# A change to a kernel

A Trainium2 kernel in Tile for eight cores. Each change is traced through the code before it is run; then its result is given, and at the end why.

## The inputs

From the reference program:

~~~python
D_MODEL = 1024
BATCH = 1
SEQ = 128
DEPTH = 2
DEC_BATCH = 1
DEC_SEQ = 128
PAST_LEN = 128
GRID_W = 64
N_MIXERS = 2
N_RET_LAYERS = (DEPTH + 1) // 2
N_CONV_LAYERS = DEPTH // 2
RET_HEADS = 4
RET_DK = D_MODEL // RET_HEADS
RET_DV = 2 * D_MODEL // RET_HEADS
RET_CHUNK = 64
ROPE_BASE = 10000.0
CONV_WIDTH = 3
N_EXPERTS = 64
TOP_K = 6
N_GROUPS = 8
TOPK_GROUPS = 4
EXPERT_FF = 256
SHARED_FF = 256
ROUTED_SCALE = 2.5
MOE_BLOCK = 128
LN_EPS = 1e-5
DEEPNORM_ALPHA = (2.0 * DEPTH) ** 0.25
DEEPNORM_BETA = (8.0 * DEPTH) ** -0.25
kernel_name = 'hybrid_retention_shortconv_moe_dit_step'
F32 = jnp.float32
_drawn_inputs = setup_float32
def setup_float32(seed: int = 0) -> dict:
    key = jax.random.key(0)
    ks = jax.random.split(key, 24)
    D = D_MODEL
    nrm = jax.random.normal
    gamma0 = 1.0 - 2.0 ** (-5.0 - np.arange(RET_HEADS, dtype=np.float32))
    logit0 = jnp.asarray(np.log(gamma0 / (1.0 - gamma0)), dtype=F32)
    return {
        'x_prompt': nrm(ks[0], (BATCH, SEQ, D), F32),
        'x_sample': nrm(ks[1], (DEC_BATCH, DEC_SEQ, D), F32),
        'state_ret': 0.5 * nrm(ks[2], (DEC_BATCH, N_RET_LAYERS, 2, RET_HEADS, RET_DK, RET_DV), F32),
        'c': nrm(ks[3], (DEC_BATCH, D), F32),
        'c_ctx': nrm(ks[4], (D,), F32),
        'ada_w': 0.5 * D ** -0.5 * nrm(ks[5], (DEPTH, D, 6 * D), F32),
        'ada_b': 0.02 * nrm(ks[6], (DEPTH, 6 * D), F32),
        'ln_g': 1.0 + 0.02 * nrm(ks[7], (DEPTH, 2, D), F32),
        'ln_b': 0.02 * nrm(ks[8], (DEPTH, 2, D), F32),
        'ret_w_in': D ** -0.5 * nrm(ks[9], (N_RET_LAYERS, D, 6 * D), F32),
        'ret_w_out': DEEPNORM_BETA * (2 * D) ** -0.5 * nrm(ks[10], (N_RET_LAYERS, 2 * D, D), F32),
        'ret_decay': logit0[None, None, :] + 0.1 * nrm(ks[11], (N_RET_LAYERS, 2, RET_HEADS), F32),
        'conv_w_in': D ** -0.5 * nrm(ks[12], (N_CONV_LAYERS, D, 3 * D), F32),
        'conv_w': CONV_WIDTH ** -0.5 * nrm(ks[13], (N_CONV_LAYERS, CONV_WIDTH, D), F32),
        'conv_w_out': DEEPNORM_BETA * D ** -0.5 * nrm(ks[14], (N_CONV_LAYERS, D, D), F32),
        'moe_router': D ** -0.5 * nrm(ks[15], (DEPTH, D, N_EXPERTS), F32),
        'moe_bias': 0.01 * nrm(ks[16], (DEPTH, N_EXPERTS), F32),
        'moe_w_gate': D ** -0.5 * nrm(ks[17], (DEPTH, N_EXPERTS, D, EXPERT_FF), F32),
        'moe_w_up': D ** -0.5 * nrm(ks[18], (DEPTH, N_EXPERTS, D, EXPERT_FF), F32),
        'moe_w_down': DEEPNORM_BETA * EXPERT_FF ** -0.5 * nrm(ks[19], (DEPTH, N_EXPERTS, EXPERT_FF, D), F32),
        'shared_w_gate': D ** -0.5 * nrm(ks[20], (DEPTH, D, SHARED_FF), F32),
        'shared_w_up': D ** -0.5 * nrm(ks[21], (DEPTH, D, SHARED_FF), F32),
        'shared_w_down': DEEPNORM_BETA * SHARED_FF ** -0.5 * nrm(ks[22], (DEPTH, SHARED_FF, D), F32),
    }
def setup_float32(seed=0):
    import zlib
    import numpy as np
    out = dict(_drawn_inputs(seed))
    spreads = {}
    factors = {}
    for name, (base, spread) in spreads.items():
        noise = np.random.default_rng([zlib.crc32(name.encode()), seed]).standard_normal(out[name].shape)
        drawn = base * np.exp(spread * noise) if base else spread * noise
        out[name] = __import__('jax').numpy.asarray(drawn.astype(out[name].dtype))
    for name, factor in factors.items():
        out[name] = (out[name] * factor).astype(out[name].dtype)
    return out
def setup_inputs():
    return {k: jnp.asarray(v).astype(jnp.bfloat16) for k, v in setup_float32(0).items()}
~~~

## The kernel

This version passes the check below.

~~~python
import numpy as np
import ml_dtypes
from concourse import bass, mybir
F32 = mybir.dt.float32
BF = mybir.dt.bfloat16
AF = mybir.ActivationFunctionType
OP = mybir.AluOpType
G8 = [list(range(8))]
ALPHA = (2.0 * 2) ** 0.25
EPS = 1e-5
CAP = 64
WINDOW = 3
NSLOT = 10
W8 = ("core_a", "core_b", "hbm")
W4 = ("core_a", "core_b")
def input_shard_spec():
    return {
        "state_ret": (None, None, None, W4, None, None),
        "ada_w": (None, None, W8),
        "ada_b": (None, W8),
        "ret_w_out": (None, W4, None),
        "ret_decay": (None, None, W4),
        "conv_w": (None, None, W8),
        "conv_w_out": (None, W8, None),
        "moe_w_gate": (None, W8, None, None),
        "moe_w_up": (None, W8, None, None),
        "moe_w_down": (None, W8, None, None),
        "shared_w_gate": (None, None, W8),
        "shared_w_up": (None, None, W8),
        "shared_w_down": (None, W8, None),
    }
def _consts():
    p = np.arange(128)
    f = np.arange(128)
    eye = np.eye(128)
    tri = (p[:, None] <= f[None, :]).astype(np.float32)
    ones = np.ones((128, 128))
    selr = np.zeros((128, 2, 32))
    for s in range(2):
        for q in range(128):
            selr[q, s, (q % 16) * 2 + s] = 1
    selt = np.zeros((128, 32))
    for q in range(128):
        selt[q, (q % 16) * 2 + (q // 16) % 2] = 1
    selc = np.zeros((128, 32))
    for u in range(32):
        selc[u % 2, u] = 1
    mm = (p[:, None] % 32 == f[None, :] % 32) / 1024.0
    e1 = np.maximum(f[None, :] - p[:, None], 0)
    e2 = np.maximum(p[:, None] - f[None, :], 0)
    n1 = np.broadcast_to(f[None, :] + 1, (128, 128))
    n2 = np.broadcast_to(128 - f[None, :], (128, 128))
    kd = np.stack([127 - p, p], 1)
    iota = np.broadcast_to(np.arange(1, CAP + 1)[None, :], (128, CAP))
    ip = (ones + eye) / 16.0
    ee = np.concatenate([e1, n1, kd[:, 0:1], e2, n2, kd[:, 1:2]], 1)
    cb = np.concatenate([eye, tri, ones, selr.reshape(128, 64), selt, selc], 1)
    cb2 = np.concatenate([ip, iota, ee], 1)
    sm = np.broadcast_to(np.array([0, EPS, 0, -0.5])[None, :], (128, 4))
    cf = np.concatenate([mm, sm], 1).astype(np.float32)
    half = 64
    fr = (10000.0 ** (-np.arange(half, dtype=np.float32) / half)).astype(np.float32)
    n = np.arange(128)
    row, col = (n // 64).astype(np.float32), (n % 64).astype(np.float32)
    cs, sn = [], []
    for pos in (row, col):
        a = (pos[:, None] * fr[None, :]).astype(np.float32)
        cs += [np.cos(a), np.cos(a)]
        sn += [-np.sin(a), np.sin(a)]
    cos, sin = np.concatenate(cs, 1), np.concatenate(sn, 1)
    tf, tb, tl = [], [], []
    for c in range(8):
        s = c % 2
        if s:
            t = np.concatenate([cos, sin, np.ones((128, 1))], 1)
        else:
            t = np.concatenate([np.ones((128, 256)), np.zeros((128, 257))], 1)
        tf.append(t)
        so = np.zeros((128, 2, 32))
        for z in range(2):
            for t in range(16):
                so[16 * c + t, z, 2 * t + z] = 1
        tb.append(np.concatenate([eye * (1 - s), eye * s, so.reshape(128, 64)], 1))
        tl.append(np.broadcast_to(np.array([1.0 - s, s])[None, :], (128, 2)))
    b = ml_dtypes.bfloat16
    return (cb.astype(b), cb2.astype(b), cf, np.stack(tf).astype(np.float32), np.stack(tb).astype(b), np.stack(tl).astype(np.float32))
def kernel(tc, ins, outs):
    nc = tc.nc
    V, S, T, P = nc.vector, nc.scalar, nc.tensor, nc.gpsimd
    cb_np, cb2_np, cf_np, tf_np, tb_np, tl_np = _consts()
    d_cb = nc.inline_tensor(cb_np, name="cbt")
    d_cb2 = nc.inline_tensor(cb2_np, name="cb2t")
    d_cf = nc.inline_tensor(cf_np, name="cft")
    d_tf = nc.inline_tensor(tf_np, name="tft")
    d_tb = nc.inline_tensor(tb_np, name="tbt")
    d_tl = nc.inline_tensor(tl_np, name="tlt")
    with (
        tc.manual_schedule(engines={mybir.EngineType.SP, mybir.EngineType.PE, mybir.EngineType.DVE, mybir.EngineType.Activation}),
        tc.sbuf_pool(name="cst", bufs=1) as cst,
        tc.sbuf_pool(name="wx", bufs=1) as wx,
        tc.sbuf_pool(name="com", bufs=1) as com,
        tc.sbuf_pool(name="tmp", bufs=2) as tmp,
        tc.psum_pool(name="ps", bufs=4) as psp,
        tc.psum_pool(name="yp", bufs=1) as ypp,
    ):
        ra_cm = tc.sbuf_pool(name="ra", bufs=1)
        ra = ra_cm.__enter__()
        act = ra
        pid = nc.sync.partition_id()
        hsy = pid // 2
        pida = nc.scalar.partition_id()
        def ps(shape, dt=F32):
            return psp.tile(shape, dt, name="ps", tag="ps")
        inflight = []
        def ld(out, in_, eng=None):
            i = (eng or nc.sync).dma_start(out=out, in_=in_)
            if eng is None:
                if len(inflight) >= WINDOW:
                    tc.add_manual_dep(i.ins, inflight[-WINDOW].name,
                                      mybir.DependencyInfo(mybir.DependencyClass.Sync, mybir.DependencyReason.DATA),
                                      reason="dma window")
                inflight.append(i.ins)
        def slot(nm):
            return wx.tile([128, 6144], BF, name=nm, tag="ew", bufs=NSLOT)
        adaw = {}
        def load_ada(l, pieces):
            adaw[l] = slot(f"adaw{l}")[:].rearrange("p (k n) -> p k n", k=8)
            w = 8 // pieces
            for hh in range(pieces):
                ld(adaw[l][:, w * hh:w * hh + w, :],
                   ins["ada_w"][l, 128 * w * hh:128 * w * (hh + 1), :].rearrange("(k p) n -> p k n", p=128))
        cb = cst.tile([128, cb_np.shape[1]], BF, name="cb")
        cb2 = ra.tile([128, cb2_np.shape[1]], BF, name="cb2")
        cf = cst.tile([128, cf_np.shape[1]], F32, name="cf")
        tf = ra.tile([128, tf_np.shape[2]], F32, name="tf")
        tb = cst.tile([128, tb_np.shape[2]], BF, name="tb")
        crow = cst.tile([16, 128], BF, name="crow")
        brow = cst.tile([12, 128], BF, name="brow")
        tl = cst.tile([128, 2], F32, name="tl")
        dec = cst.tile([128, 2], BF, name="dec")
        iotat = cst.tile([128, CAP], BF, name="iotat")
        ld(crow[0:8, :], ins["c_ctx"][:].rearrange("(k p) -> k p", p=128), S)
        ld(crow[8:16, :], ins["c"][0, :].rearrange("(k p) -> k p", p=128), S)
        ld(cb[:], d_cb[:, :], S)
        ld(tb[:], d_tb[bass.ds(pida, 1), :, :].rearrange("o p f -> (o p) f"), S)
        ld(brow[:], ins["ada_b"][:, :].rearrange("l (j p) -> (l j) p", p=128), S)
        ld(tl[:], d_tl[bass.ds(pida, 1), :, :].rearrange("o p f -> (o p) f"), S)
        ld(dec[:], ins["ret_decay"][0, :, :].rearrange("d o -> o d").to_broadcast([128, 2]), S)
        load_ada(0, 4)
        xs = act.tile([128, 2, 1024], BF, name="xs")
        ld(xs[:, 0, :], ins["x_prompt"][0, :, :])
        ld(xs[:, 1, :], ins["x_sample"][0, :, :])
        ld(cb2[:], d_cb2[:, :])
        ident = cb[:, 0:128]
        tri = cb[:, 128:256]
        ones = cb[:, 256:384]
        selr = cb[:, 384:448]
        selt = cb[:, 448:480]
        mm = cf[:, 0:128]
        eps3 = cf[:, 128:131]
        nhalf = cf[:, 131:132]
        ipt = cb2[:, 0:128]
        o = 128 + CAP
        ee = [cb2[:, o + 257 * d:o + 257 * (d + 1)] for d in range(2)]
        win = [slot(f"win{i}")[:].rearrange("p (k n) -> p k n", k=4) for i in range(2)]
        wsrc = ins["ret_w_in"][0, :, :].rearrange("(k p) n -> p k n", p=128)
        def load_win(o_, base, w):
            for i in range(2):
                ld(win[i][:, :, o_:o_ + w], wsrc[:, 4 * i:4 * i + 4, bass.ds(hsy * w + base, w)])
        lng = cst.tile([128, 4, 256], BF, name="lng")
        lnb = cst.tile([128, 4, 256], BF, name="lnb")
        rw = cst.tile([128, 2, 8, 64], BF, name="rw")
        rbias = cst.tile([32, 2, 64], BF, name="rbias")
        shgu = cst.tile([128, 2, 8, 64], BF, name="shgu")
        shd = cst.tile([32, 2, 1024], BF, name="shd")
        cw3 = cst.tile([3, 128], BF, name="cw3")
        small = []
        for (t, nm) in ((lng, "ln_g"), (lnb, "ln_b")):
            src = ins[nm][:, :, :].rearrange("i j (q f) -> q (i j) f", q=4)
            for q in range(4):
                small.append((t[32 * q:32 * q + 32], src[q:q + 1].to_broadcast([32, 4, 256])))
        small.append((rbias[:], ins["moe_bias"][:, :].unsqueeze(0).to_broadcast([32, 2, 64])))
        for l in range(2):
            small.append((rw[:, l], ins["moe_router"][l, :, :].rearrange("(k p) e -> p k e", p=128)))
            small.append((shgu[:, l, :, 0:32], ins["shared_w_gate"][l, :, :].rearrange("(k p) e -> p k e", p=128)))
            small.append((shgu[:, l, :, 32:64], ins["shared_w_up"][l, :, :].rearrange("(k p) e -> p k e", p=128)))
            small.append((shd[:, l], ins["shared_w_down"][l, :, :]))
            if l == 0:
                small.append((cw3[:], ins["conv_w"][0, :, :]))
        small.reverse()
        def ld_small():
            if small:
                o_, i_ = small.pop()
                nc.sync.dma_start(out=o_, in_=i_)
        load_win(0, 0, 256)
        load_win(256, 1024, 256)
        ld(tf[:], d_tf[bass.ds(pid, 1), :, :].rearrange("o p f -> (o p) f"))
        ld(cf[:], d_cf[:, :])
        load_win(512, 2048, 512)
        wos = slot("wos")
        s0 = wos[:, 4096:6144].rearrange("p (d k v) -> p d k v", d=2, k=2)
        ld(s0, ins["state_ret"][0, 0, :, 0, :, :].rearrange("d (k p) v -> p d k v", p=128))
        load_win(1024, 4096, 512)
        wout = wos[:, 0:4096].rearrange("p (k n) -> p k n", k=4)
        for z in range(2):
            ld(wout[:, 2 * z:2 * z + 2], ins["ret_w_out"][0, 256 * z:256 * z + 256, :].rearrange("(k p) n -> p k n", p=128))
            ld_small()
        expw = {}
        def load_expert(l, e):
            t = slot(f"ew{l}_{e}")
            g = t[:, 0:2048].rearrange("p (k f) -> p k f", k=8)
            u = t[:, 2048:4096].rearrange("p (k f) -> p k f", k=8)
            d = t[:, 4096:6144].rearrange("p (k f) -> p k f", k=2)
            ld(g, ins["moe_w_gate"][l, e, :, :].rearrange("(k p) f -> p k f", p=128))
            ld_small()
            ld(u, ins["moe_w_up"][l, e, :, :].rearrange("(k p) f -> p k f", p=128))
            ld_small()
            ld(d, ins["moe_w_down"][l, e, :, :].rearrange("(k p) f -> p k f", p=128))
            ld_small()
            expw[l, e] = (g, u, d)
        def bcast(out_ap, in_ap, **pat):
            with tc.collective(replica_groups=G8, shared_outs=[out_ap], sems=1) as cc:
                (r,) = cc.sems
                inc = cc.remote_dma_broadcast_einops(out_ap, in_ap, remote_sem=r, **pat)
                cc.wait_inc(r, inc, acquire=[out_ap])
        csil = cst.tile([16, 128], BF, name="csil")
        S.activation(csil[:], crow[:], AF.Silu)
        ct_ps = ps([128, 16], BF)
        T.transpose(ct_ps[:], csil[:], ident[0:16, 0:16])
        condT = cst.tile([128, 2, 8], BF, name="condT")
        V.tensor_copy(condT[:].rearrange("p a b -> p (a b)"), ct_ps[:])
        V.tensor_copy(iotat[:], cb2[:, 128:128 + CAP])
        gam = cst.tile([128, 2], F32, name="gam")
        V.tensor_scalar(gam[:], dec[:], -40.0, None, OP.max)
        S.activation(gam[:], gam[:], AF.Exp, scale=-1.0)
        S.activation(gam[:], gam[:], AF.Ln, bias=1.0)
        V.tensor_scalar(gam[:], gam[:], -1.0, None, OP.mult)
        pw = act.tile([128, 2, 257], F32, name="pw")
        for d in range(2):
            S.activation(pw[:, d, :], ee[d], AF.Exp, scale=gam[:, d:d + 1])
        bt_ps = ps([128, 12], BF)
        T.transpose(bt_ps[:], brow[:], ident[0:12, 0:12])
        biasT = cst.tile([128, 2, 6], F32, name="biasT")
        V.tensor_copy(biasT[:].rearrange("p l j -> p (l j)"), bt_ps[:])
        def ada(l):
            pa = ps([128, 6, 2])
            for k in range(8):
                for j in range(6):
                    T.matmul(pa[:, j, :], adaw[l][:, k, 128 * j:128 * j + 128], condT[:, :, k], start=(k == 0 and j == 0), stop=(k == 7 and j == 5))
            mine = com.tile([128, 6, 2], F32, name="adam")
            V.tensor_tensor(mine[:], pa[:], biasT[:, l, :].unsqueeze(2).to_broadcast([128, 6, 2]), OP.add)
            full = cst.tile([128, 48, 2], F32, name=f"adaf{l}")
            bcast(full[:].rearrange("p (r j) c -> p r (j c)", r=8), mine[:].rearrange("p j c -> p (j c)"), repeat="R p f -> S p R f")
            return full
        mods0 = ada(0)
        for e in range(4):
            load_expert(0, e)
        load_ada(1, 2)
        for e in range(4, 8):
            load_expert(0, e)
        csl = slot("conv")
        cwin = csl[:, 0:3072].rearrange("p (k n) -> p k n", k=8)
        cwout = csl[:, 3072:4096]
        csrc = ins["conv_w_in"][0, :, :].rearrange("(k p) n -> p k n", p=128)
        for b_ in range(3):
            ld(cwin[:, :, 128 * b_:128 * b_ + 128], csrc[:, :, bass.ds(pid * 128 + 1024 * b_, 128)])
        ld(cwout, ins["conv_w_out"][0, :, :])
        xt = [ps([128, 4, 128]) for _ in range(2)]
        for k in range(8):
            for s in range(2):
                T.matmul(xt[k // 4][:, k % 4, :], xs[:, s, 128 * k:128 * k + 128], tb[:, 128 * s:128 * s + 128], start=(s == 0), stop=(s == 1))
        modA = cst.tile([128, 16], F32, name="modA")
        V.tensor_scalar(modA[:], mods0[:, 0:16, 0], tl[:, 0:1], None, OP.mult)
        modT = cst.tile([128, 16], F32, name="modT")
        V.scalar_tensor_tensor(modT[:], mods0[:, 0:16, 1], tl[:, 1:2], modA[:], OP.mult, OP.add)
        V.tensor_scalar(modT[:, 8:16], modT[:, 8:16], 1.0, None, OP.add)
        hT = act.tile([128, 8, 128], BF, name="hT0")
        for k in range(8):
            if k % 2:
                V.tensor_scalar(hT[:, k, :], xt[k // 4][:, k % 4, :], modT[:, 8 + k:9 + k], modT[:, k:k + 1], OP.mult, OP.add)
            else:
                S.activation(hT[:, k, :], xt[k // 4][:, k % 4, :], AF.Identity, bias=modT[:, k:k + 1], scale=modT[:, 8 + k:9 + k])
        dd = act.tile([128, 128], F32, name="dd")
        V.tensor_tensor(dd[:], pw[:, 0, 0:128], pw[:, 1, 0:128], OP.mult)
        V.tensor_tensor(dd[:], dd[:], ipt, OP.mult)
        qd = act.tile([128, 2, 128], F32, name="qd")
        V.tensor_scalar(qd[:], pw[:, :, 128:256], tf[:, 512:513], None, OP.mult)
        kd = act.tile([128, 2], F32, name="kd")
        V.tensor_scalar(kd[:], pw[:, :, 256], 1.0 / 16.0, None, OP.mult)
        def proj(o_):
            pt = ps([128, 512])
            for k in range(8):
                T.matmul(pt[:], hT[:, k, :], win[k // 4][:, k % 4, o_:o_ + 512], start=(k == 0), stop=(k == 7))
            return pt
        qk_ps = proj(0)
        v_ps = proj(512)
        cos, sin = tf[:, 0:256], tf[:, 256:512]
        t1 = act.tile([128, 2, 256], F32, name="t1")
        t2 = act.tile([128, 2, 2, 2, 64], F32, name="t2")
        qv = qk_ps[:].rearrange("p (a f) -> p a f", a=2)
        V.tensor_tensor(t1[:], qv, cos.unsqueeze(1).to_broadcast([128, 2, 256]), OP.mult)
        q5 = qk_ps[:].rearrange("p (a h x c) -> p a h x c", a=2, h=2, x=2)
        s5 = sin.rearrange("p (h x c) -> p h x c", h=2, x=2)
        for x in range(2):
            V.tensor_tensor(t2[:, :, :, x, :], q5[:, :, :, 1 - x, :], s5[:, :, x, :].unsqueeze(1).to_broadcast([128, 2, 2, 64]), OP.mult)
        qr = act.tile([128, 512], BF, name="qr")
        V.tensor_tensor(qr[:], t1[:].rearrange("p a f -> p (a f)"), t2[:].rearrange("p a h x c -> p (a h x c)"), OP.add)
        vb = act.tile([128, 512], BF, name="vb")
        S.activation(vb[:], v_ps[:], AF.Copy)
        tq = ps([128, 4, 128], BF)
        for j in range(4):
            T.transpose(tq[:, j, :], qr[:, 128 * j:128 * j + 128], ident)
        qT = act.tile([128, 4, 128], BF, name="qT")
        V.tensor_copy(qT[:], tq[:])
        qx = act.tile([128, 2, 2, 128], BF, name="qx")
        for d in range(2):
            V.tensor_tensor(qx[:, d], qT[:, 0:2, :], qd[:, d, :].unsqueeze(1).to_broadcast([128, 2, 128]), OP.mult)
        sc = ps([128, 128])
        for j in range(2):
            T.matmul(sc[:], qT[:, 2 + j, :], qT[:, j, :], start=(j == 0), stop=(j == 1))
        pb = act.tile([128, 128], BF, name="pb")
        V.tensor_tensor(pb[:], sc[:], dd[:], OP.mult)
        o_ps = ps([128, 512])
        T.matmul(o_ps[:], pb[:], vb[:], start=True, stop=False)
        for d in range(2):
            for j in range(2):
                T.matmul(o_ps[:], qx[:, d, j, :], s0[:, d, j, :], start=False, stop=(d == 1 and j == 1))
        g_ps = proj(1024)
        gs = act.tile([128, 512], BF, name="gs")
        S.activation(gs[:], g_ps[:], AF.Silu)
        bs = act.tile([128, 6], F32, name="bs")
        V.bn_stats(bs[:], o_ps[:])
        ag = act.tile([128, 2], F32, name="ag")
        V.bn_aggr(ag[:], bs[:])
        rs = act.tile([128, 1], F32, name="rs")
        V.tensor_scalar(rs[:], ag[:, 1:2], EPS, None, OP.add)
        P.tensor_tensor(rs[:], rs[:], nhalf, OP.pow)
        on = act.tile([128, 512], F32, name="on")
        V.tensor_scalar(on[:], o_ps[:], ag[:, 0:1], rs[:], OP.subtract, OP.mult)
        go = act.tile([128, 512], BF, name="go")
        V.tensor_tensor(go[:], on[:], gs[:], OP.mult)
        tg = ps([128, 4, 128], BF)
        for j in range(4):
            T.transpose(tg[:, j, :], go[:, 128 * j:128 * j + 128], ident)
        gT = act.tile([128, 4, 128], BF, name="gT")
        S.activation(gT[:], tg[:], AF.Copy)
        yr = [ps([128, 512]) for _ in range(2)]
        for n in range(2):
            for j in range(4):
                T.matmul(yr[n][:], gT[:, j, :], wout[:, j, 512 * n:512 * n + 512], start=(j == 0), stop=(j == 3))
        ysb = act.tile([128, 1024], BF, name="ysr")
        S.activation(ysb[:, 0:512], yr[0][:], AF.Copy)
        V.tensor_copy(ysb[:, 512:1024], yr[1][:])
        yrec = act.tile([128, 1024], BF, name="yrec")
        bcast(yrec[:], ysb[:], rearrange="R (S t) f -> S (R t) f")
        ks = act.tile([128, 2, 256], BF, name="ks")
        for d in range(2):
            V.tensor_scalar(ks[:, d], qr[:, 256:512], kd[:, d:d + 1], None, OP.mult)
        st = com.tile([128, 2, 2, 512], BF, name="st")
        for d in range(2):
            for j in range(2):
                sp_ = ps([128, 512])
                T.matmul(sp_[:], ks[:, d, 128 * j:128 * j + 128], vb[:], start=True, stop=True)
                if j:
                    V.tensor_copy(st[:, d, j, :], sp_[:])
                else:
                    S.activation(st[:, d, j, :], sp_[:], AF.Copy)
        strec = nc.dram_tensor("strec", [8, 128, 2048], BF)
        def send_states():
            bcast(strec[:, :, :], st[:].rearrange("p d j v -> p (d j v)"), repeat="R p f -> S R p f")
        def store_states():
            for h in range(4):
                for d in range(2):
                    nc.sync.dma_start(
                        out=outs[2][0, 0, d, h, :, :].rearrange("(k p) v -> p k v", p=128),
                        in_=strec[2 * h, :, 1024 * d:1024 * d + 1024].rearrange("p (k v) -> p k v", k=2))
        def modtab(full, kind):
            bc = tmp.tile([128, 8, 16, 2], BF, name="bc")
            P.tensor_copy(bc[:], full[:, 8 * kind:8 * kind + 8, :].unsqueeze(2).to_broadcast([128, 8, 16, 2]))
            pt = ps([128, 256])
            for q in range(4):
                for j in range(2):
                    T.matmul(pt[32 * q:32 * q + 32, 128 * j:128 * j + 128], bc[:, 2 * q + j].rearrange("p t s -> p (t s)"), ident, start=True, stop=True)
            return pt
        def gate_table(i, full, kind):
            t = cst.tile([128, 256], F32, name=f"gt{i}")
            V.tensor_copy(t[:], modtab(full, kind)[:])
            return t
        def h_tables(i, full, ksh, ksc):
            psc = modtab(full, ksc)
            g2 = cst.tile([128, 256], F32, name=f"g2_{i}")
            b2 = cst.tile([128, 256], F32, name=f"b2_{i}")
            V.scalar_tensor_tensor(g2[:], psc[:], 1.0, lng[:, i, :], OP.add, OP.mult)
            V.scalar_tensor_tensor(b2[:], psc[:], 1.0, lnb[:, i, :], OP.add, OP.mult)
            psh = modtab(full, ksh)
            V.tensor_tensor(b2[:], b2[:], psh[:], OP.add)
            return g2, b2
        xops = ps([128, 256])
        for q in range(4):
            for s in range(2):
                T.matmul(xops[32 * q:32 * q + 32, :], tb[:, 256 + 32 * s:288 + 32 * s], xs[:, s, 256 * q:256 * q + 256], start=(s == 0), stop=(s == 1))
        xa = tmp.tile([128, 256], F32, name="xa")
        V.tensor_scalar(xa[:], xops[:], ALPHA, None, OP.mult)
        gt = {0: gate_table(0, mods0, 2), 1: gate_table(1, mods0, 5)}
        htab = {0: h_tables(0, mods0, 3, 4)}
        def ln_stage(i, red, xa, last=False):
            yps = ps([128, 256])
            for q in range(4):
                for n, (l_, rf) in enumerate(red):
                    T.matmul(yps[32 * q:32 * q + 32, :], l_, rf(q), start=(n == 0), stop=(n == len(red) - 1))
            r = com.tile([128, 256], F32, name="r")
            t = com.tile([128, 256], F32, name="t")
            st3 = com.tile([128, 3], F32, name="st3")
            V.tensor_tensor(t[:], yps[:], gt[i][:], OP.mult)
            V.scalar_tensor_tensor(r[:], t[:], 1.0, xa[:], OP.mult, OP.add, accum_out=st3[:, 0:1])
            sq = com.tile([128, 256], F32, name="sq")
            S.activation(sq[:], r[:], AF.Square, accum_out=st3[:, 1:2])
            V.tensor_scalar(st3[:, 2:3], st3[:, 0:1], -1.0, None, OP.mult)
            mps = ps([128, 3])
            T.matmul(mps[:], mm, st3[:], start=True, stop=True)
            mv = com.tile([128, 3], F32, name="mv")
            V.tensor_tensor(mv[:], mps[:], eps3, OP.add)
            var = com.tile([128, 1], F32, name="var")
            V.scalar_tensor_tensor(var[:], mv[:, 0:1], mv[:, 2:3], mv[:, 1:2], OP.mult, OP.add)
            rstd = com.tile([128, 1], F32, name="rstd")
            P.tensor_tensor(rstd[:], var[:], nhalf, OP.pow)
            h = None
            if not last:
                g2, b2 = htab[i]
                hg = com.tile([128, 256], F32, name="hg")
                V.scalar_tensor_tensor(hg[:], r[:], mv[:, 0:1], g2[:], OP.subtract, OP.mult)
                h = com.tile([128, 256], F32, name="h")
                V.scalar_tensor_tensor(h[:], hg[:], rstd[:], b2[:], OP.mult, OP.add)
            xg = com.tile([128, 256], F32, name="xg")
            V.scalar_tensor_tensor(xg[:], r[:], mv[:, 0:1], lng[:, i, :], OP.subtract, OP.mult)
            xn = com.tile([128, 256], BF if last else F32, name="xnl" if last else "xn")
            V.scalar_tensor_tensor(xn[:], xg[:], rstd[:], lnb[:, i, :], OP.mult, OP.add)
            nxa = None
            if not last:
                nxa = tmp.tile([128, 256], F32, name="xa")
                V.tensor_scalar(nxa[:], xn[:], ALPHA, None, OP.mult)
            return h, xn, nxa
        identf = cst.tile([128, 128], F32, name="identf")
        P.tensor_copy(identf[:], ident)
        def transposed(i, h):
            hp = ps([128, 2, 128])
            for j in range(2):
                T.transpose(hp[:, j, :], h[:, 128 * j:128 * j + 128], identf[:])
            return hp
        rb05 = cst.tile([32, 2, 64], F32, name="rb05")
        V.tensor_scalar(rb05[:], rbias[:], 0.5, None, OP.add)
        def topk(l, hi, lo):
            lp = ps([32, 64])
            for a, src in enumerate((hi, lo)):
                for k in range(8):
                    q, j = k // 2, k % 2
                    T.matmul(lp[:], src[:, 128 * j + 32 * q:128 * j + 32 * q + 32], rw[:, l, k, :],
                             start=(a == 0 and k == 0), stop=(a == 1 and k == 7))
            th = act.tile([32, 64], F32, name="th")
            S.activation(th[:], lp[:], AF.Tanh, scale=0.5)
            sel = act.tile([32, 8, 8], F32, name="sel")
            V.scalar_tensor_tensor(sel[:].rearrange("p a b -> p (a b)"), th[:], 0.5, rb05[:, l, :], OP.mult, OP.add)
            sco = act.tile([32, 64], F32, name="sco")
            P.tensor_scalar(sco[:], th[:], 0.5, 0.5, OP.mult, OP.add)
            gm = act.tile([32, 8, 8], F32, name="gm")
            for g in range(8):
                V.max(gm[:, g, :], sel[:, g, :])
            gsc = act.tile([32, 8], F32, name="gsc")
            V.tensor_tensor(gsc[:], gm[:, :, 0], gm[:, :, 1], OP.add)
            g8 = act.tile([32, 8], F32, name="g8")
            V.max(g8[:], gsc[:])
            pen = act.tile([32, 8], F32, name="pen")
            V.tensor_scalar(pen[:], gsc[:], g8[:, 3:4], -1e30, OP.is_lt, OP.mult)
            msel = act.tile([32, 64], F32, name="msel")
            V.tensor_tensor(msel[:].rearrange("p (a b) -> p a b", a=8), sel[:], pen[:].unsqueeze(2).to_broadcast([32, 8, 8]), OP.add)
            e8 = act.tile([32, 8], F32, name="e8")
            V.max(e8[:], msel[:])
            wk = act.tile([32, 64], F32, name="wk")
            den = act.tile([32, 1], F32, name="den")
            V.scalar_tensor_tensor(wk[:], msel[:], e8[:, 5:6], sco[:], OP.is_ge, OP.mult, accum_out=den[:])
            comb = act.tile([32, 64], F32, name="comb")
            rd = act.tile([32, 1], F32, name="rd")
            V.reciprocal(rd[:], den[:])
            V.tensor_scalar(comb[:], wk[:], rd[:], 2.5, OP.mult, OP.mult)
            return comb
        def moe(l, h, hooks={}):
            hp = transposed(l, h)
            hTb = act.tile([128, 256], BF, name="hTb")
            S.activation(hTb[:], hp[:].rearrange("p j f -> p (j f)"), AF.Copy)
            lo = act.tile([128, 256], BF, name="lo")
            V.tensor_tensor(lo[:], hp[:].rearrange("p j f -> p (j f)"), hTb[:], OP.subtract)
            hb = act.tile([128, 256], BF, name="hb")
            S.activation(hb[:], h[:], AF.Copy)
            hn = act.tile([128, 2, 1024], BF, name="hn", tag="x4", bufs=3)
            hTa = act.tile([128, 8, 256], BF, name="hTa", tag="x4", bufs=3)
            cr = act.tile([128, 2, 8], F32, name="cr")
            with tc.collective(replica_groups=G8, shared_outs=[hn[:], hTa[:], cr[:]], sems=3) as cc:
                inc = 0
                for s in range(2):
                    inc += cc.remote_dma_broadcast_einops(
                        hn[:, s, :].rearrange("p (q f) -> p q f", q=4), hb[s::2, :], remote_sem=cc.sems[0],
                        repeat="R (q t) f -> S (R t) q f", sizes={"q": 4})
                cc.wait_inc(cc.sems[0], inc, acquire=[hn[:]])
                inc = cc.remote_dma_broadcast_einops(hTa[:], hTb[:], remote_sem=cc.sems[1], repeat="R p f -> S p R f")
                cc.wait_inc(cc.sems[1], inc, acquire=[hTa[:]])
                comb = topk(l, hTb, lo)
                inc = cc.remote_dma_broadcast_einops(cr[:], comb[:], remote_sem=cc.sems[2],
                                                     rearrange="R (t s) (S e) -> S (R t) s e", sizes={"s": 2, "e": 8})
                cc.wait_inc(cc.sems[2], inc, acquire=[cr[:]])
            def shared():
                shp = ps([64, 8, 32])
                for k in range(8):
                    q, j = k // 2, k % 2
                    T.matmul(shp[:], shgu[:, l, k, :], hTa[:, :, j * 128 + q * 32:j * 128 + q * 32 + 32], start=(k == 0), stop=(k == 7))
                sg = act.tile([32, 8, 32], F32, name="sg")
                S.activation(sg[:], shp[0:32], AF.Silu)
                shT = act.tile([32, 128, 2], BF, name="shT")
                V.tensor_tensor(shT[:].rearrange("p (r t) s -> p r (t s)", r=8), sg[:], shp[32:64], OP.mult)
                return shT
            shT = shared()
            mk = act.tile([128, 2, 8], BF, name="mk")
            V.tensor_scalar(mk[:], cr[:], 0.0, None, OP.is_gt)
            rk = ps([128, 2, 8])
            T.matmul(rk[:, 0, :], tri, mk[:, 0, :], start=True, stop=True)
            T.matmul(rk[:, 1, :], tri, mk[:, 1, :], start=True, stop=False)
            T.matmul(rk[:, 1, :], ones, mk[:, 0, :], start=False, stop=True)
            pos = act.tile([128, 2, 8], F32, name="pos")
            V.tensor_tensor(pos[:], rk[:], mk[:], OP.mult)
            yacc = [[ypp.tile([128, 512], F32, name=f"y{s}{n}", tag=f"y{s}{n}") for n in range(2)] for s in range(2)]
            ST, XG, HID = {}, {}, {}
            SM = {}
            def slots(pr):
                Sm = act.tile([128, 2, 2, CAP], BF, name="Sm", tag="Sm", bufs=4)
                V.tensor_tensor(Sm[:], iotat[:].unsqueeze(1).unsqueeze(1).to_broadcast([128, 2, 2, CAP]),
                                pos[:, :, 2 * pr:2 * pr + 2].unsqueeze(3).to_broadcast([128, 2, 2, CAP]), OP.is_equal)
                Sw = act.tile([128, 2, 2, CAP], BF, name="Sw", tag="Sw", bufs=4)
                P.tensor_tensor(Sw[:], Sm[:], cr[:, :, 2 * pr:2 * pr + 2].unsqueeze(3).to_broadcast([128, 2, 2, CAP]), OP.mult)
                SM[pr] = Sm
                ST[pr] = Sw
            def gather(pr):
                Sm = SM[pr]
                xg = act.tile([128, 8, 2 * CAP], BF, name="xgT", tag="xgT", bufs=2)
                for half in range(2):
                    gp = ps([128, 4, 2 * CAP])
                    for k4 in range(4):
                        k = 4 * half + k4
                        for s in range(2):
                            T.matmul(gp[:, k4, :], hn[:, s, 128 * k:128 * k + 128], Sm[:, s].rearrange("p e c -> p (e c)"),
                                     start=(s == 0), stop=(s == 1))
                    if half:
                        V.tensor_copy(xg[:, 4:8, :], gp[:])
                    else:
                        S.activation(xg[:, 0:4, :], gp[:], AF.Copy)
                XG[pr] = xg
            def gateup(pr):
                gu = ps([128, 2, 2, 2, CAP])
                for e in range(2):
                    for w in range(2):
                        wt = expw[l, 2 * pr + e][w]
                        for fb in range(2):
                            for k in range(8):
                                T.matmul(gu[:, w, e, fb, :], wt[:, k, 128 * fb:128 * fb + 128],
                                         XG[pr][:, k, e * CAP:(e + 1) * CAP], start=(k == 0), stop=(k == 7))
                sg2 = tmp.tile([128, 2, 2, CAP], F32, name="sg2")
                S.activation(sg2[:], gu[:, 0], AF.Silu)
                hid = tmp.tile([128, 2, 2, CAP], BF, name="hid")
                V.tensor_tensor(hid[:], sg2[:], gu[:, 1], OP.mult)
                HID[pr] = hid
            def scat(pr):
                stp = ps([128, 2, 128], BF)
                for s in range(2):
                    T.transpose(stp[:, s, :], ST[pr][:, s].rearrange("p e c -> p (e c)"), ident)
                sts = tmp.tile([128, 2, 128], BF, name="sts")
                V.tensor_copy(sts[:], stp[:])
                ST[pr] = sts
            YB = {}
            def down(pr):
                yb = tmp.tile([128, 1024], BF, name="yb")
                for n in range(2):
                    yp = ps([128, 512])
                    for fb in range(2):
                        for e in range(2):
                            d = expw[l, 2 * pr + e][2]
                            T.matmul(yp[64 * e:64 * e + 64, :], HID[pr][:, e, fb, :], d[:, fb, 512 * n:512 * n + 512], start=(fb == 0), stop=(fb == 1))
                    if n:
                        V.tensor_copy(yb[:, 512:1024], yp[:])
                    else:
                        S.activation(yb[:, 0:512], yp[:], AF.Copy)
                YB[pr] = yb
            def scatter(pr):
                for n in range(2):
                    for s in range(2):
                        T.matmul(yacc[s][n][:], ST[pr][:, s, :], YB[pr][:, 512 * n:512 * n + 512], start=(pr == 0), stop=(pr == 3))
            slots(0)
            gather(0)
            slots(1)
            gateup(0)
            gather(1)
            for pr in range(4):
                if pr < 2:
                    slots(pr + 2)
                if pr < 3:
                    gateup(pr + 1)
                scat(pr)
                down(pr)
                if pr < 2:
                    gather(pr + 2)
                if pr == 2:
                    for s in range(2):
                        for n in range(2):
                            T.matmul(yacc[s][n][:], shT[:, :, s], shd[:, l, 512 * n:512 * n + 512], start=False, stop=False)
                scatter(pr)
                if pr in hooks:
                    hooks[pr]()
            return yacc
        def reduce_out(yacc):
            ys = act.tile([128, 2, 2, 512], BF, name="ys", tag="x4", bufs=3)
            rec = act.tile([128, 2, 2, 512], BF, name="rec", tag="x4", bufs=3)
            with tc.collective(replica_groups=G8, shared_outs=[rec[:]], sems=2) as cc:
                for n in range(2):
                    S.activation(ys[:, n, 0, :], yacc[0][n][:], AF.Copy)
                    V.tensor_copy(ys[:, n, 1, :], yacc[1][n][:])
                    inc = cc.remote_dma_broadcast_einops(rec[:, n], ys[:, n], remote_sem=cc.sems[n],
                                                         rearrange="R (S t) s f -> S (R t) s f")
                    cc.wait_inc(cc.sems[n], inc, acquire=[rec[:, n]])
            return [(selr[:, 32 * s:32 * s + 32], lambda q, s=s: rec[:, q // 2, s, 256 * (q % 2):256 * (q % 2) + 256]) for s in range(2)]
        h, _, xa = ln_stage(0, [(selt, lambda q: yrec[:, 256 * q:256 * q + 256])], xa)
        ra_cm.__exit__(None, None, None)
        ma_cm = tc.sbuf_pool(name="ma", bufs=1)
        act = ma_cm.__enter__()
        mods1 = []
        def ada1():
            send_states()
            mods1.append(ada(1))
        def layer1_tables():
            m = mods1[0]
            gt[2] = gate_table(2, m, 2)
            gt[3] = gate_table(3, m, 5)
            htab[1] = h_tables(1, m, 0, 1)
            htab[2] = h_tables(2, m, 3, 4)
        yacc = moe(0, h, {0: ada1, 2: layer1_tables})
        red = reduce_out(yacc)
        for e in range(8):
            load_expert(1, e)
        h, _, xa = ln_stage(1, red, xa)
        hp = transposed(2, h)
        hTb = act.tile([128, 256], BF, name="hTbc")
        S.activation(hTb[:], hp[:].rearrange("p j f -> p (j f)"), AF.Copy)
        hTa = act.tile([128, 8, 256], BF, name="hTa", tag="x4", bufs=3)
        bcast(hTa[:], hTb[:], repeat="R p f -> S p R f")
        wcp = ps([128, 4], BF)
        T.transpose(wcp[:, 0:3], cw3[:], ident[0:3, 0:3])
        wc = cst.tile([128, 3], F32, name="wc")
        V.tensor_copy(wc[:], wcp[:, 0:3])
        cp = [ps([128, 8, 32]) for _ in range(3)]
        for b_ in range(3):
            for k in range(8):
                q, j = k // 2, k % 2
                T.matmul(cp[b_][:], cwin[:, k, 128 * b_:128 * b_ + 128], hTa[:, :, j * 128 + q * 32:j * 128 + q * 32 + 32], start=(k == 0), stop=(k == 7))
        flat = lambda t_: t_[:].rearrange("p r u -> p (r u)")
        cg = act.tile([128, 256], F32, name="cg")
        S.activation(cg[:], flat(cp[1]), AF.Copy)
        u = act.tile([128, 128, 2], F32, name="u")
        V.tensor_tensor(u[:].rearrange("p n s -> p (n s)"), cg[:], flat(cp[2]), OP.mult)
        cu = act.tile([128, 128, 2], F32, name="cu")
        V.tensor_scalar(cu[:], u[:], wc[:, 1:2], None, OP.mult)
        for (w, dst, src_) in ((0, slice(1, None), slice(0, -1)), (2, slice(0, -1), slice(1, None))):
            V.scalar_tensor_tensor(cu[:, dst, 0], u[:, src_, 0], wc[:, w:w + 1], cu[:, dst, 0], OP.mult, OP.add)
            u2 = u[:, :, 1].rearrange("p (a b) -> p a b", a=2)
            c2 = cu[:, :, 1].rearrange("p (a b) -> p a b", a=2)
            V.scalar_tensor_tensor(c2[:, :, dst], u2[:, :, src_], wc[:, w:w + 1], c2[:, :, dst], OP.mult, OP.add)
        tT = act.tile([128, 128, 2], BF, name="tT")
        V.tensor_tensor(tT[:].rearrange("p n s -> p (n s)"), cu[:].rearrange("p n s -> p (n s)"), flat(cp[0]), OP.mult)
        yacc = [[ypp.tile([128, 512], F32, name=f"y{s}{n}", tag=f"y{s}{n}") for n in range(2)] for s in range(2)]
        for s in range(2):
            for n in range(2):
                T.matmul(yacc[s][n][:], tT[:, :, s], cwout[:, 512 * n:512 * n + 512], start=True, stop=True)
        red = reduce_out(yacc)
        h, _, xa = ln_stage(2, red, xa)
        store_states()
        yacc = moe(1, h)
        red = reduce_out(yacc)
        _, xn, _ = ln_stage(3, red, xa, last=True)
        fin = act.tile([128, 8, 256], BF, name="fin", tag="x4", bufs=3)
        bcast(fin[:], xn[:], repeat="R p f -> S p R f")
        for s in range(2):
            dst = outs[s][0, :, :].rearrange("(r t) (q f) -> q t r f", r=8, q=4)
            for q in range(4):
                eng = nc.sync if (q + s) % 2 else nc.scalar
                eng.dma_start(out=dst[q], in_=fin[32 * q + s:32 * q + 32:2])
        ma_cm.__exit__(None, None, None)
~~~

## The check

Each version is built for the chip and then run in the instruction-level simulator with its race detector on. The run must end, and the outputs must be finite and agree with the reference within bounds. A version can fail by a data race, a semaphore race, a deadlock, NaN or inf, wrong values, a read of memory that it has not written, or a refusal by the build. The simulator fills memory that was never written with NaN and refuses most reads of bytes that still belong to an earlier tile. Tile gives a tile its slot at its first write; tiles of one tag take their slots in the order in which the code first writes them, while other ready work may be reordered; a deadlock over slots is found when the kernel is built.

## Change 1, to the kernel above

~~~diff
--- before.py
+++ after.py
@@ -1,6 +1,7 @@
 import numpy as np
 import ml_dtypes
 from concourse import bass, mybir
+from concourse.replica_groups import get_dma_mask_from_physical, logical_to_physical_core_id
 F32 = mybir.dt.float32
 BF = mybir.dt.bfloat16
 AF = mybir.ActivationFunctionType
@@ -9,7 +10,6 @@
 ALPHA = (2.0 * 2) ** 0.25
 EPS = 1e-5
 CAP = 64
-WINDOW = 3
 NSLOT = 10
 W8 = ("core_a", "core_b", "hbm")
 W4 = ("core_a", "core_b")
@@ -112,11 +112,12 @@
         def ps(shape, dt=F32):
             return psp.tile(shape, dt, name="ps", tag="ps")
         inflight = []
+        window = [4]
         def ld(out, in_, eng=None):
             i = (eng or nc.sync).dma_start(out=out, in_=in_)
             if eng is None:
-                if len(inflight) >= WINDOW:
-                    tc.add_manual_dep(i.ins, inflight[-WINDOW].name,
+                if len(inflight) >= window[0]:
+                    tc.add_manual_dep(i.ins, inflight[-window[0]].name,
                                       mybir.DependencyInfo(mybir.DependencyClass.Sync, mybir.DependencyReason.DATA),
                                       reason="dma window")
                 inflight.append(i.ins)
@@ -253,6 +254,7 @@
             bcast(full[:].rearrange("p (r j) c -> p r (j c)", r=8), mine[:].rearrange("p j c -> p (j c)"), repeat="R p f -> S p R f")
             return full
         mods0 = ada(0)
+        window[0] = 2
         for e in range(4):
             load_expert(0, e)
         load_ada(1, 2)
@@ -365,15 +367,32 @@
                     V.tensor_copy(st[:, d, j, :], sp_[:])
                 else:
                     S.activation(st[:, d, j, :], sp_[:], AF.Copy)
-        strec = nc.dram_tensor("strec", [8, 128, 2048], BF)
+        strec = nc.dram_tensor("strec", [4, 128, 2048], BF)
+        def to_rank0(shared, dst_of, src, ranks, acquire):
+            with tc.collective(replica_groups=G8, shared_outs=[shared], sems=1, alternate_barrier_sems=True) as cc:
+                sem = cc.sems[0]
+                for arm in tc.SwitchCoreId([mybir.EngineType.Pool]):
+                    base = arm.logical - arm.logical % 8
+                    rank = arm.logical % 8
+                    node = arm.node_id_4
+                    def mask(r):
+                        return get_dma_mask_from_physical(logical_to_physical_core_id(base + r, node),
+                                                          logical_to_physical_core_id(base, node))
+                    root = logical_to_physical_core_id(base, node)
+                    if rank in ranks:
+                        cc.remote_dma(dst_of(rank), src, remote_sem=sem, pid=root % 8, routing_id=arm.pa.rid, dma_engine_mask=mask(rank))
+                    else:
+                        cc.wait_entry_barrier(synchronizes=[])
+                    if rank == 0:
+                        cc.wait_inc(sem, sum(mask(r).bit_count() for r in ranks), acquire=[acquire])
         def send_states():
-            bcast(strec[:, :, :], st[:].rearrange("p d j v -> p (d j v)"), repeat="R p f -> S R p f")
+            to_rank0(strec[:, :, :], lambda r: strec[r // 2], st[:].rearrange("p d j v -> p (d j v)"), (0, 2, 4, 6), strec[:, :, :])
         def store_states():
             for h in range(4):
                 for d in range(2):
                     nc.sync.dma_start(
                         out=outs[2][0, 0, d, h, :, :].rearrange("(k p) v -> p k v", p=128),
-                        in_=strec[2 * h, :, 1024 * d:1024 * d + 1024].rearrange("p (k v) -> p k v", k=2))
+                        in_=strec[h, :, 1024 * d:1024 * d + 1024].rearrange("p (k v) -> p k v", k=2))
         def modtab(full, kind):
             bc = tmp.tile([128, 8, 16, 2], BF, name="bc")
             P.tensor_copy(bc[:], full[:, 8 * kind:8 * kind + 8, :].unsqueeze(2).to_broadcast([128, 8, 16, 2]))
@@ -492,30 +511,35 @@
             hb = act.tile([128, 256], BF, name="hb")
             S.activation(hb[:], h[:], AF.Copy)
             hn = act.tile([128, 2, 1024], BF, name="hn", tag="x4", bufs=3)
-            hTa = act.tile([128, 8, 256], BF, name="hTa", tag="x4", bufs=3)
             cr = act.tile([128, 2, 8], F32, name="cr")
-            with tc.collective(replica_groups=G8, shared_outs=[hn[:], hTa[:], cr[:]], sems=3) as cc:
+            with tc.collective(replica_groups=G8, shared_outs=[hn[:], cr[:]], sems=2) as cc:
                 inc = 0
                 for s in range(2):
                     inc += cc.remote_dma_broadcast_einops(
                         hn[:, s, :].rearrange("p (q f) -> p q f", q=4), hb[s::2, :], remote_sem=cc.sems[0],
                         repeat="R (q t) f -> S (R t) q f", sizes={"q": 4})
                 cc.wait_inc(cc.sems[0], inc, acquire=[hn[:]])
-                inc = cc.remote_dma_broadcast_einops(hTa[:], hTb[:], remote_sem=cc.sems[1], repeat="R p f -> S p R f")
-                cc.wait_inc(cc.sems[1], inc, acquire=[hTa[:]])
                 comb = topk(l, hTb, lo)
-                inc = cc.remote_dma_broadcast_einops(cr[:], comb[:], remote_sem=cc.sems[2],
+                inc = cc.remote_dma_broadcast_einops(cr[:], comb[:], remote_sem=cc.sems[1],
                                                      rearrange="R (t s) (S e) -> S (R t) s e", sizes={"s": 2, "e": 8})
-                cc.wait_inc(cc.sems[2], inc, acquire=[cr[:]])
+                cc.wait_inc(cc.sems[1], inc, acquire=[cr[:]])
             def shared():
-                shp = ps([64, 8, 32])
+                hT2 = act.tile([128, 2, 8, 128], BF, name="hT2", tag="x4", bufs=3)
+                for s in range(2):
+                    tp = ps([128, 8, 128], BF)
+                    for k in range(8):
+                        T.transpose(tp[:, k, :], hn[:, s, 128 * k:128 * k + 128], ident)
+                    if s:
+                        V.tensor_copy(hT2[:, s], tp[:])
+                    else:
+                        S.activation(hT2[:, s], tp[:], AF.Copy)
+                shp = ps([64, 2, 128])
                 for k in range(8):
-                    q, j = k // 2, k % 2
-                    T.matmul(shp[:], shgu[:, l, k, :], hTa[:, :, j * 128 + q * 32:j * 128 + q * 32 + 32], start=(k == 0), stop=(k == 7))
-                sg = act.tile([32, 8, 32], F32, name="sg")
+                    T.matmul(shp[:], shgu[:, l, k, :], hT2[:, :, k, :], start=(k == 0), stop=(k == 7))
+                sg = act.tile([32, 2, 128], F32, name="sg")
                 S.activation(sg[:], shp[0:32], AF.Silu)
-                shT = act.tile([32, 128, 2], BF, name="shT")
-                V.tensor_tensor(shT[:].rearrange("p (r t) s -> p r (t s)", r=8), sg[:], shp[32:64], OP.mult)
+                shT = act.tile([32, 2, 128], BF, name="shT")
+                V.tensor_tensor(shT[:], sg[:], shp[32:64], OP.mult)
                 return shT
             shT = shared()
             mk = act.tile([128, 2, 8], BF, name="mk")
@@ -608,7 +632,7 @@
                 if pr == 2:
                     for s in range(2):
                         for n in range(2):
-                            T.matmul(yacc[s][n][:], shT[:, :, s], shd[:, l, 512 * n:512 * n + 512], start=False, stop=False)
+                            T.matmul(yacc[s][n][:], shT[:, s, :], shd[:, l, 512 * n:512 * n + 512], start=False, stop=False)
                 scatter(pr)
                 if pr in hooks:
                     hooks[pr]()
@@ -642,6 +666,7 @@
         red = reduce_out(yacc)
         for e in range(8):
             load_expert(1, e)
+        store_states()
         h, _, xa = ln_stage(1, red, xa)
         hp = transposed(2, h)
         hTb = act.tile([128, 256], BF, name="hTbc")
@@ -677,12 +702,11 @@
                 T.matmul(yacc[s][n][:], tT[:, :, s], cwout[:, 512 * n:512 * n + 512], start=True, stop=True)
         red = reduce_out(yacc)
         h, _, xa = ln_stage(2, red, xa)
-        store_states()
         yacc = moe(1, h)
         red = reduce_out(yacc)
         _, xn, _ = ln_stage(3, red, xa, last=True)
         fin = act.tile([128, 8, 256], BF, name="fin", tag="x4", bufs=3)
-        bcast(fin[:], xn[:], repeat="R p f -> S p R f")
+        to_rank0(fin[:], lambda r: fin[:, r, :], xn[:], range(8), fin[:])
         for s in range(2):
             dst = outs[s][0, :, :].rearrange("(r t) (q f) -> q t r f", r=8, q=4)
             for q in range(4):
~~~

### Trace

1. Hunks, in order.
 - Import of `get_dma_mask_from_physical` and `logical_to_physical_core_id`; `WINDOW` is removed.
 - `window = [4]` is read inside `ld`, and set to 2 after `mods0`.
 - `strec` shrinks from [8,128,2048] to [4,128,2048]. The new helper `to_rank0` uses one semaphore and a per-core switch on Pool. `store_states` reads `strec[h]`.
 - In `moe`, the `hTa` broadcast and its semaphore go. `hT2` (tag x4) comes from 16 PE transposes through two `ps` tiles. `shp`, `sg` and `shT` change to [.., 2, 128].
 - The shared matmul uses `shT[:, s, :]`.
 - `store_states()` moves from after `ln_stage(2)` to before `ln_stage(1)`.
 - `fin` goes through `to_rank0`.

2. Window. The first four `ld` calls on SP have `len(inflight)` 0..3, so they add no dependency. The fifth names `inflight[-4]`, the first call. After `window[0] = 2` a load names the one two places back. Every edge points to an earlier SP instruction, so no cycle arises. Nothing else mentions `WINDOW`. Closed.

3. Does `shared` still see the right features? `hn` is filled with `"R (q t) f -> S (R t) q f"`, so partition 16R+t is a token and column 256q+f a feature. Block k, columns 128k..128k+127, therefore holds features 128k+p. The old form read `j * 128 + q * 32` with k = 2q+j, which is feature 256q+128j+p = 128k+p. `shgu[:, l, k, :]` was loaded with `(k p) e`. For k=0, 3 and 7 the rows agree. The rounding also agrees: `hb` and `hTb` are both bf16 copies of `h`.

4. Legality of the transposes. `tp` is [128,8,128] bf16, 2048 bytes, one bank. Input, identity and output are all bf16. The Trainium skill's PSUM page says a 2-byte transpose writes pairs and lands correctly for unit step, even length and a 4-byte start; each run is 128 elements starting at 256k bytes. Such a transpose never accumulates, so its clearing of the bank's bits harms nothing here. ScalarE and VectorE may read bf16 from PSUM.

5. `shp` is [64,2,128] fp32, 1024 bytes. The moving operand `hT2[:, :, k, :]` has 256 columns and partition step one row. One accumulation group covers the whole output, start at k=0 and stop at k=7. `shp[32:64]` times `sg` on 0..31 is the same partition shift as before, with only one SBUF input. `shT` has K=32, M=128 tokens in order 16R+t, which is the row order of `yacc`. The values close.

6. Slots. Tag x4 has three slots of 4096 bytes, and `hT2` is 2·8·128·2 = 4096. First writes run: hn, hT2, rec, ys (hn is done after the gathers); conv hTa, rec, ys; layer 1 hn, hT2, rec, ys, fin. Each predecessor's readers come earlier in code. Does `ps` with four buffers jam? `tp` s=0 and s=1 are each drained before `shp` is consumed, and `hp` and `lp` end before them. No cycle.

7. Removed waits: `cc.wait_inc(cc.sems[1], inc, acquire=[hTa[:]])` guarded only `hTa`. `hT2` is read after local writes, and `hn` keeps its own wait on `sems[0]`. `cr` now uses `sems[1]` of two. Closed.

8. `to_rank0`, state call. The closure `mask` reads `base` and `node` inside the same loop trip, so no stale capture. Ranks 0,2,4,6 send `st` to `strec[r // 2]` = 0,1,2,3; `hsy = pid // 2` makes that head h, and even ranks hold the prompt stream, as the old `strec[2 * h]` selected. Ranks 1,3,5,7 take `wait_entry_barrier`. Rank 0 waits on the sum of `mask(r).bit_count()` over the same ranks and with the same mask function, so the target equals one increment per engine used, if each engine posts one. How `remote_dma` counts is not printed.

9. Semaphore reuse: can a non-root rank run ahead into the next collective? Yes, since it has no completion wait, and its next entry barrier may be signalled while rank 0 still waits. `alternate_barrier_sems=True` is passed for the collective; the following `ada(1)` broadcast uses the default. Data increments target a semaphore only on rank 0, where the matching wait precedes rank 0's next collective on Pool. No conflict is shown.

10. What do ranks 1..7 read? `store_states` and the last loop run on every core. On them no line writes `strec` or `fin`. Their `outs` then get unwritten DRAM, or whatever `fin`'s slot held before it. On rank 0 every row is written: four of `strec`, eight `fin[:, r, :]`. Whether the check takes the other cores' copies of an unsharded output, or faults a plain DMA of such bytes, is not printed. `shared_outs` and `acquire` declare these tiles as written for tracking. This remains the one serious suspicion.

11. `st` has one write and `xn` is the last one, so a source still in flight is not overwritten. Senders reach their transfers after the entry barrier, which covers rank 0's release of `fin`'s slot before `fin` lands.

12. The moved `store_states` sits behind `load_expert(1, ...)` on SP. Its `strec` writes were queued at hook 0 of `moe(0)`, and nothing those writes need stands behind the stores. No cycle.

13. Weighing: the arithmetic, slots, banks and rank 0's waits hold. The riskiest new access is the non-root read of `fin` and `strec`; on rank 0 it is closed by `cc.wait_inc(sem, sum(mask(r).bit_count() for r in ranks), acquire=[acquire])`. If other ranks' bytes count, a read of unwritten memory would be met first, in `store_states`. The forecast is a pass, with that as the chief risk.

Verdict before the run: it passes the check (chance of passing: 64 in 100).

### Result

The version produced NaN or inf.

~~~text
concourse.bass_interp.WorkerFailure: Worker process crashed during simulation: 2 (exit code 1), 3 (exit code 1), 4 (exit code 1), 5 (exit code 1), 6 (exit code 1), 7 (exit code 1), 8 (exit code 1)
Worker 2 raised bass_rust.NonfiniteError: strec has 131072 nan elements, 100%
(The other workers' errors are in this exception's `raised`, and on stderr.)
~~~

## Trying a fix

Step 10 found it. Worker 2's 131072 NaN elements are one store's `strec[h, :, 1024 * d:1024 * d + 1024]`, 128 × 1024, unwritten outside rank 0. The `fin` stores have the same slip. Both need a rank 0 arm; Pool already runs such arms.

~~~diff
--- before.py
+++ after.py
@@ -389,9 +389,11 @@
             to_rank0(strec[:, :, :], lambda r: strec[r // 2], st[:].rearrange("p d j v -> p (d j v)"), (0, 2, 4, 6), strec[:, :, :])
         def store_states():
-            for h in range(4):
-                for d in range(2):
-                    nc.sync.dma_start(
-                        out=outs[2][0, 0, d, h, :, :].rearrange("(k p) v -> p k v", p=128),
-                        in_=strec[h, :, 1024 * d:1024 * d + 1024].rearrange("p (k v) -> p k v", k=2))
+            for arm in tc.SwitchCoreId([mybir.EngineType.Pool]):
+                if arm.logical % 8 == 0:
+                    for h in range(4):
+                        for d in range(2):
+                            P.dma_start(
+                                out=outs[2][0, 0, d, h, :, :].rearrange("(k p) v -> p k v", p=128),
+                                in_=strec[h, :, 1024 * d:1024 * d + 1024].rearrange("p (k v) -> p k v", k=2))
         def modtab(full, kind):
             bc = tmp.tile([128, 8, 16, 2], BF, name="bc")
@@ -708,8 +710,9 @@
         fin = act.tile([128, 8, 256], BF, name="fin", tag="x4", bufs=3)
         to_rank0(fin[:], lambda r: fin[:, r, :], xn[:], range(8), fin[:])
-        for s in range(2):
-            dst = outs[s][0, :, :].rearrange("(r t) (q f) -> q t r f", r=8, q=4)
-            for q in range(4):
-                eng = nc.sync if (q + s) % 2 else nc.scalar
-                eng.dma_start(out=dst[q], in_=fin[32 * q + s:32 * q + 32:2])
+        for arm in tc.SwitchCoreId([mybir.EngineType.Pool]):
+            if arm.logical % 8 == 0:
+                for s in range(2):
+                    dst = outs[s][0, :, :].rearrange("(r t) (q f) -> q t r f", r=8, q=4)
+                    for q in range(4):
+                        P.dma_start(out=dst[q], in_=fin[32 * q + s:32 * q + 32:2])
         ma_cm.__exit__(None, None, None)
~~~

Only rank 0, which receives all four blocks of `strec` and all eight of `fin`, now reads them, after the counts announced for `acquire`. The other ranks issue no output store. The risks are that the check also takes their outputs, that an arm without instructions is refused, or that plain transfers from Pool inside a switch upset its semaphore accounting. A pass is somewhat more likely than a failure. Chance of passing: 62 in 100.

The patched version passed the check.

The run confirms that reads kept to rank 0 end the failure, and that the check accepts ranks 1 to 7 leaving their outputs unwritten; the patched version was not run on a chip. The patch cures the fault. It gives up issuing the stores from SP and ScalarE, and the other ranks' output copies. Neither the `strec` nor the `fin` hunk was tested alone.

## Why change 1 failed

The deciding rule is printed in the check: "The simulator fills memory that was never written with NaN", and non-finite values fail. `wait_inc` stands only in the `rank == 0` arm, and the join pads the other arms up to its count, so nothing hangs on ranks 1 to 7 and their stores go ahead. Before the change `bcast` filled both buffers on all cores.

On a chip the seven cores would store meaningless bytes into their own copies, which the patched version leaves unwritten, so only the checker objects.

The trace in hindsight. Step 10 found the fault and then set it aside: "Whether the check takes the other cores' copies of an unsharded output, or faults a plain DMA of such bytes, is not printed." The second half is printed, in the check's rule on unwritten memory. The first half did not matter for this failure, since the read comes first. Step 13 then forecast a pass with this as its chief risk; the line that it quotes closes the read on rank 0 only, as it says. Its condition "If other ranks' bytes count" is wrong: the read of unwritten memory fails on those ranks whether or not their outputs are compared.

Step 9 is also wrong in saying "the matching wait precedes rank 0's next collective on Pool": `cc.wait_inc` by default executes nothing and holds no engine. Later accesses to the acquired buffer wait.

The second fault named in step 10, `fin` on ranks 1 to 7, was not reached by the failing run. In the patched version those ranks no longer read `fin`.

To carry over. When a broadcast to all cores becomes a send to one, list every later read of the destination and check that it is restricted to the receiving core, or that the other cores' copy is written first. A wait declared in the root's arm supplies no data to the other cores.
